# A change to a kernel

A Trainium2 kernel in raw Bass. Each change is traced through the code before it is run; then its result is given, and at the end why.

## The inputs

From the reference program:

~~~python
D_MODEL = 1024
BATCH = 1
SEQ = 256
DEPTH = 1
CHUNK = 64
CONV_WIDTH = 1024
CONV_K = 3
SSM_WIDTH = 512
SSM_GROUP = 16
SSM_GROUPS = SSM_WIDTH // SSM_GROUP
SSM_STATE = 64
DT_MIN = 1e-3
DT_MAX = 1e-1
N_BRANCHES = 2
IN_COLS = 3 * CONV_WIDTH + SSM_WIDTH + N_BRANCHES * D_MODEL
N_EXPERT_GROUPS = 4
EXPERTS_PER_GROUP = 8
N_EXPERTS = N_EXPERT_GROUPS * EXPERTS_PER_GROUP
EXPERT_FF = 512
TOP_K_INNER = 2
EPS = 1e-6
kernel_name = "hybrid_conv_s5_hiermoe_block"
_drawn_inputs = setup_inputs
def setup_inputs(seed: int = 0) -> dict:
    key = jax.random.key(seed)
    ks = jax.random.split(key, 24)
    f32 = jnp.float32
    nrm = lambda k, shape, scale: jax.random.normal(k, shape, f32) * scale
    L_, D = DEPTH, D_MODEL
    G, N, H = SSM_GROUPS, SSM_STATE, SSM_GROUP
    return {
        "x": nrm(ks[0], (BATCH, SEQ, D), 1.0),
        "norm_mix": 1.0 + nrm(ks[1], (L_, D), 0.01),
        "w_in": nrm(ks[2], (L_, D, IN_COLS), D ** -0.5),
        "conv_w": nrm(ks[3], (L_, CONV_K, 1, CONV_WIDTH), CONV_K ** -0.5),
        "conv_b": nrm(ks[4], (L_, CONV_WIDTH), 0.01),
        "w_conv_out": nrm(ks[5], (L_, CONV_WIDTH, D), CONV_WIDTH ** -0.5),
        "ssm_a_re": -0.5 + nrm(ks[6], (L_, G, N), 0.01),
        "ssm_a_im": jnp.pi * jnp.arange(N, dtype=f32)[None, None, :] + nrm(ks[7], (L_, G, N), 0.01),
        "ssm_log_dt": jax.random.uniform(ks[8], (L_, G), f32, math.log(DT_MIN), math.log(DT_MAX)),
        "ssm_b_re": nrm(ks[9], (L_, G, N, H), (2 * H) ** -0.5),
        "ssm_b_im": nrm(ks[10], (L_, G, N, H), (2 * H) ** -0.5),
        "ssm_c_re": nrm(ks[11], (L_, G, H, N), (2 * N) ** -0.5),
        "ssm_c_im": nrm(ks[12], (L_, G, H, N), (2 * N) ** -0.5),
        "ssm_d": nrm(ks[13], (L_, SSM_WIDTH), 1.0),
        "w_glu_a": nrm(ks[14], (L_, SSM_WIDTH, D), SSM_WIDTH ** -0.5),
        "w_glu_b": nrm(ks[15], (L_, SSM_WIDTH, D), SSM_WIDTH ** -0.5),
        "gate_bias": nrm(ks[16], (L_, N_BRANCHES, D), 0.01),
        "w_o": nrm(ks[17], (L_, D, D), D ** -0.5),
        "norm_ffn": 1.0 + nrm(ks[18], (L_, D), 0.01),
        "w_route_group": nrm(ks[19], (L_, D, N_EXPERT_GROUPS), D ** -0.5),
        "b_route_group": nrm(ks[20], (L_, N_EXPERT_GROUPS), 0.01),
        "w_route_expert": nrm(ks[21], (L_, D, N_EXPERTS), D ** -0.5),
        "b_route_expert": nrm(ks[22], (L_, N_EXPERTS), 0.01),
        "w_gate": nrm(jax.random.fold_in(ks[23], 0), (L_, N_EXPERTS, D, EXPERT_FF), D ** -0.5),
        "w_up": nrm(jax.random.fold_in(ks[23], 1), (L_, N_EXPERTS, D, EXPERT_FF), D ** -0.5),
        "w_down": nrm(jax.random.fold_in(ks[23], 2), (L_, N_EXPERTS, EXPERT_FF, D), EXPERT_FF ** -0.5),
        "norm_final": 1.0 + nrm(jax.random.fold_in(ks[23], 3), (D,), 0.01),
    }
def setup_inputs(seed=0):
    import zlib
    import numpy as np
    out = dict(_drawn_inputs(seed))
    spreads = {}
    factors = {'conv_b': 3.541,
     'ssm_a_re': 64.0,
     'ssm_log_dt': 16.452,
     'ssm_b_re': 25.32,
     'ssm_b_im': 17.075,
     'ssm_c_im': 12.059,
     'gate_bias': 8.0,
     'norm_ffn': 2.712,
     'b_route_group': 3.612,
     'b_route_expert': 8.0,
     'norm_final': 34.49,
     'ssm_a_im': 4.196,
     'ssm_c_re': 8.0}
    for name, (base, spread) in spreads.items():
        noise = np.random.default_rng([zlib.crc32(name.encode()), seed]).standard_normal(out[name].shape)
        drawn = base * np.exp(spread * noise) if base else spread * noise
        out[name] = __import__('jax').numpy.asarray(drawn.astype(out[name].dtype))
    for name, factor in factors.items():
        out[name] = (out[name] * factor).astype(out[name].dtype)
    return out
~~~

## The kernel

This version passes the check below. Parts that the changes do not touch are left out, as marked.

~~~python
from contextlib import ExitStack
import concourse.bass as bass
from concourse import mybir
D = 1024
T = 256
P = 128
KD = D // P
TB = T // P
SSM = 512
YB = SSM // P
GROUPS, STATE, GH = 32, 64, 16
ST = GROUPS * STATE // P
NEG, EG, NE = 4, 8, 32
FF = 512
KF = FF // P
EPS = 1e-6
UNIT = 4096
RING = 8
MIX_UNITS = 17
SLOTS = 32
PACK = P // SLOTS
PACKS = NE // PACK
PACK_UNITS = 12
BODY_PACKS = 2
BODY_UNITS = BODY_PACKS * PACK_UNITS
BODIES = PACKS // BODY_PACKS
ROUNDS = T // SLOTS
UNSELECTED = 1.0e4
TWO_PI = 6.283185307179586
PI_HI, PI_MID = 6.28125, 0.0019350051879882812
PI_LO = TWO_PI - PI_HI - PI_MID
ROUNDER = 12582912.0
PI_CLAMP = 3.1415925
EULER = 2.718281828459045
MASKED = -1.0e30
R_GMIX, R_CONVW, R_CONVB, R_GATEB, R_SSMD, R_ARE, R_AIM, N_ROWS = 0, 8, 32, 40, 56, 60, 76, 92
EVEN_BANKS, ODD_BANKS = (0, 1, 4, 5), (2, 3, 6, 7)
N_MAIN = 48
N_LOGITS = NEG + NE
S5_LAG = 2
def mixer_schedule():
    order, step = [], 0
    for g in range(N_MAIN):
        order.append(("main", g))
        if g >= 4 and g % 2 == 0 and step < ST + S5_LAG:
            order.append(("s5", step))
            step += 1
    while step < ST + S5_LAG:
        order.append(("s5", step))
        step += 1
    return order
def block_kernel(nc, x_in, norm_mix, w_in, conv_w, conv_b, w_conv_out, a_re, a_im, log_dt, b_re, b_im,
                 c_re, c_im, ssm_d, w_glu_a, w_glu_b, gate_bias, w_o, norm_ffn, w_rg, b_rg, w_re, b_re_,
                 w_gate, w_up, w_down, norm_final, out):
    f32 = mybir.dt.float32
    i32 = mybir.dt.int32
    bf16 = mybir.dt.bfloat16
    ALU = mybir.AluOpType
    ACT = mybir.ActivationFunctionType
    AX = mybir.AxisListType
    SCHEDULE = mixer_schedule()
    ctx = ExitStack()
    with ctx:
        def sb(name, shape, dt=f32):
            return ctx.enter_context(nc.sbuf_tensor(name, shape, dt))
        def sem(name):
            return ctx.enter_context(nc.semaphore(name))
        ring = sb("ring", [P, RING, UNIT])
        rows = sb("rows", [N_ROWS, P])
        cols = sb("cols", [P, 128])
# ... lines 71 to 92 left out
        def region(name, n):
            flat = sb(name, [P, n])
            def view(at, *shape):
                size = 1
                for d in shape:
                    size *= d
                assert at + size <= n
                names = "abcd"[:len(shape)]
                form = f"p ({' '.join(names)}) -> p {' '.join(names)}"
                return flat[:, at:at + size].rearrange(form, **dict(zip(names, shape)))
            return view
        x_region = region("x_region", UNIT)
        hT = x_region(TB * D, KD, T)
# ... lines 106 to 110 left out
        zb = h2_region(0, 2, ST, 2 * GH)
        zc = h2_region(D, 2, YB, 2, STATE)
        s_sb = h2_region(0, 4, 2, T)
        h2 = h2_region(0, TB, KD, P)
# ... lines 115 to 121 left out
        btmp = z_region(512, 4, ST, GH)
        cld = z_region(1536, 2, YB, STATE)
        z_sb = z_region(0, KD, T)
        xT = z_region(0, KD, P)
        silu = z_region(1024, FF)
        act_sb = z_region(1536, KF, P)
        u_region = region("u_region", D)
        uT = u_region(0, YB, T)
        g_ffn = u_region(0, D)
        y_region = region("y_region", D)
        yT = y_region(0, YB, T)
        g_fin = y_region(0, D)
        conv_region = region("conv_region", 8 * T + 8)
# ... lines 135 to 146 left out
        BT = s5_region(0, YB, 2, P)
        CT = s5_region(1024, 2, YB, P)
# ... lines 149 to 155 left out
        bank = [ctx.enter_context(nc.psum_tensor(f"bank{i}", [P, 512], f32)) for i in range(8)]
        loaded = [sem(f"loaded{i}") for i in range(RING)]
        extra_in = [sem(f"extra_in{i}") for i in range(3)]
        units_used = sem("units_used")
        expert_units = sem("expert_units")
        x_in_s = [sem(f"x_in{i}") for i in range(TB)]
# ... lines 162 to 211 left out
        gb_ready = sem("gb_ready")
        glu_psum = sem("glu_psum")
        glu_sig = sem("glu_sig")
        mixed_ready = sem("mixed_ready")
# ... lines 216 to 221 left out
        lgT_psum = sem("lgT_psum")
        lgT_ready = sem("lgT_ready")
        logits_psum = sem("logits_psum")
        residual_psum = sem("residual_psum")
        group_sum = sem("group_sum")
        weight_ready = sem("weight_ready")
        expin_ready = sem("expin_ready")
        exp_ready = sem("exp_ready")
        member_ready = sem("member_ready")
        rank_psum = sem("rank_psum")
        most_ready = sem("most_ready")
        sel_ready = sem("sel_ready")
        wsel_ready = sem("wsel_ready")
        gather_psum = sem("gather_psum")
        wselT_psum = sem("wselT_psum")
        wselT_ready = sem("wselT_ready")
        xT_act = sem("xT_act")
        xT_dve = sem("xT_dve")
        up_psum = sem("up_psum")
        silu_ready = sem("silu_ready")
        act_ready = sem("act_ready")
        actT_psum = sem("actT_psum")
        actT_ready = sem("actT_ready")
        down_psum = sem("down_psum")
        y_act = sem("y_act")
        y_dve = sem("y_dve")
        slots_moved = sem("slots_moved")
        moe_psum = sem("moe_psum")
        fg_ready = sem("fg_ready")
        out_act = sem("out_act")
        out_dve = sem("out_dve")
        stored = sem("stored")
        EXTRAS = 3
        order = [(MIX_UNITS + i) % RING for i in range(BODY_UNITS)]
        SLOT_OF = [RING, RING + 1] + order[:RING] + [RING + 2] + order[RING:BODY_UNITS - EXTRAS]
        slots = [(ring[:, i, :], loaded[i]) for i in range(RING)]
        slots += list(zip((extra0, extra1, extra2), extra_in))
        MIX_FILLS = [len(range(i, MIX_UNITS, RING)) for i in range(RING)] + [0] * EXTRAS
        def last_in_slot(v):
            earlier = [w for w in range(v) if SLOT_OF[w] == SLOT_OF[v]]
            later = [w for w in range(BODY_UNITS) if SLOT_OF[w] == SLOT_OF[v]]
            return earlier[-1] if earlier else later[-1] - BODY_UNITS
        def mix_slot(u):
            return ring[:, u % RING, :]
        def mix_loaded(eng, u):
            eng.wait_ge(loaded[u % RING], 16 * (u // RING + 1))
        def w8(u):
            return mix_slot(u).rearrange("p (k n) -> p k n", k=KD)
        def w4(u):
            return mix_slot(u).rearrange("p (k n) -> p k n", k=4)
        U_U, U_XBC, U_CO, U_GA, U_GB, U_GLUB, U_GLUA, U_WO = 0, 1, 7, 9, 11, 13, 14, 15
        def psum_half(i):
            return bank[i // 2][:, (i % 2) * T:(i % 2) * T + T]
        def scaled_half(b, h):
            half = slice(512 * h, 512 * h + 512)
            return (h2[:, b, :, 64 * h:64 * h + 64].rearrange("p k q -> p q k"),
                    x_sb[:, b, half].rearrange("p (q k) -> p q k", k=KD),
                    g_ffn[:, half].rearrange("p (q k) -> p q k", k=KD))
        block = ctx.enter_context(nc.Block())
        @block.sync
        def _(sp):
            def in_cols(c0):
                return w_in[0].rearrange("(k p) n -> p k n", p=P)[:, :, c0:c0 + 512]
            xbc = [in_cols(part * D + half * 512) for half in range(2) for part in range(3)]
            co = w_conv_out[0].rearrange("(k p) n -> p k n", p=P)
            wo = w_o[0].rearrange("(k p) n -> p k n", p=P)
            sources = [in_cols(3 * D)] + xbc + [co[:, :, 0:512], co[:, :, 512:D]]
            sources += [in_cols(3 * D + SSM + i * 512) for i in range(4)]
            sources += [w_glu_b[0].rearrange("(k p) n -> p k n", p=P), w_glu_a[0].rearrange("(k p) n -> p k n", p=P)]
            sources += [wo[:, 0:4, :], wo[:, 4:8, :]]
            assert len(sources) == MIX_UNITS
            for r, n, src in ((R_GMIX, KD, norm_mix[0]), (R_CONVW, 3 * KD, conv_w[0].rearrange("a b c -> (a b c)")),
                              (R_CONVB, KD, conv_b[0]), (R_GATEB, 2 * KD, gate_bias[0].rearrange("a c -> (a c)")),
                              (R_SSMD, YB, ssm_d[0]), (R_ARE, ST, a_re[0].rearrange("g n -> (g n)")),
                              (R_AIM, ST, a_im[0].rearrange("g n -> (g n)"))):
                sp.dma_start(rows[r:r + n, :], src.rearrange("(r c) -> r c", c=P)).then_inc(rows_in, 16)
            sp.dma_start(logdt_row[:], log_dt[0:1, :]).then_inc(rows_in, 16)
            for u, src in enumerate(sources):
                if u == 1:
                    for i, part in enumerate((b_re, b_im)):
                        sp.dma_start(bld[:, i], part[0].rearrange("(t g) n h -> (g n) t h", g=2)).then_inc(b_in, 16)
                    for i, part in enumerate((c_re, c_im)):
                        sp.dma_start(cld[:, i], part[0].rearrange("(b g) h n -> (g h) b n", g=8)).then_inc(c_in, 16)
                if u == 5:
                    sp.dma_start(wr[:, :, 0:NEG], w_rg[0].rearrange("(p k) n -> p k n", p=P)).then_inc(route_in, 16)
                    sp.dma_start(wr[:, :, NEG:], w_re[0].rearrange("(p k) n -> p k n", p=P)).then_inc(route_in, 16)
                    sp.dma_start(br[:, 0:NEG], b_rg.to_broadcast([P, NEG])).then_inc(route_in, 16)
                    sp.dma_start(br[:, NEG:], b_re_.to_broadcast([P, NE])).then_inc(route_in, 16)
                if u >= RING:
                    sp.wait_ge(units_used, u - RING + 1)
                sp.dma_start(mix_slot(u).rearrange("p (k n) -> p k n", k=src.shape[1]), src).then_inc(loaded[u % RING], 16)
            gate_v = w_gate[0].rearrange("e (p k) n -> p e (k n)", p=P)
            up_v = w_up[0].rearrange("e (p k) n -> p e (k n)", p=P)
            down_v = w_down[0].rearrange("e (p c) n -> p e (c n)", p=P)
            def load_round(bodies_before):
                with sp.Fori(0, BODIES) as it:
                    for v in range(BODY_UNITS):
                        pk, w = v // PACK_UNITS, v % PACK_UNITS
                        dst, landed = slots[SLOT_OF[v]]
                        first = it * (BODY_PACKS * PACK) + pk * PACK
                        last = last_in_slot(v)
                        if SLOT_OF[v] == RING + 2:
                            sp.wait_ge(residual_psum, 1)
                            sp.wait_ge(h2_ready, TB)
                        elif last < 0 and SLOT_OF[v] < RING:
                            sp.wait_ge(units_used, MIX_UNITS - RING + v - 1)
                        sp.wait_ge(expert_units, (bodies_before + it + 1) * BODY_UNITS + (last + 1))
                        if w < 8:
                            view = gate_v if w % 2 == 0 else up_v
                            src = view[:, bass.ds(first, PACK), (w // 2) * 1024:(w // 2 + 1) * 1024]
                        else:
                            src = down_v[:, bass.ds(first, PACK), (w - 8) * D:(w - 7) * D]
                        sp.dma_start(dst.rearrange("p (e n) -> p e n", e=PACK), src).then_inc(landed, 16)
            sp.wait_ge(s_ready, ST)
            sp.wait_ge(q_used, ST)
            load_round(0)
            sp.wait_ge(most_ready, 1)
            most_r = sp.value_load(most[0:1, 0:1], min_val=0, max_val=T)
            with sp.If(most_r > SLOTS):
                with sp.Fori(1, ROUNDS) as rnd:
                    with sp.If(most_r > rnd * SLOTS):
                        load_round(rnd * BODIES)
            for b, done in ((1, out_dve), (0, out_act)):
                sp.wait_ge(done, 1)
                sp.dma_start(out[0, b * P:(b + 1) * P, :], x_sb[:, b, :]).then_inc(stored, 16)
            sp.wait_ge(stored, 16 * TB)
        @block.gpsimd
        def _(pool):
            steps = [0]
            def link(ins):
                steps[0] += 1
                ins.then_inc(pool_step, 1)
                pool.wait_ge(pool_step, steps[0])
            nc.gpsimd.memset(halfneg[:], -0.5)
            nc.gpsimd.memset(minus_one[:], -1.0)
# ... lines 357 to 396 left out
            def state_sums(t):
                s, sp = s_sb[:, t % 4], sprod[:, t % 2]
                pool.wait_ge(q_ready, t + 1)
                nc.gpsimd.tensor_tensor(s[:, 0, :], s[:, 0, :], sp[:, 1, :], ALU.subtract)
                nc.gpsimd.tensor_tensor(s[:, 1, :], s[:, 1, :], sp[:, 0, :], ALU.add).then_inc(s_ready, 1)
            rotations(0)
            rotations(1)
            for t in range(ST):
                state_sums(t)
                if t % 4 == 3 and t // 4 + 2 < YB:
                    rotations(t // 4 + 2)
            def route_weights():
                pool.wait_ge(exp_ready, 2)
                link(nc.gpsimd.tensor_scalar(rs[:, 10, :], rs[:, 9, :], 1.0, None, ALU.add))
                pool.wait_ge(group_sum, 1)
                link(nc.gpsimd.tensor_tensor(rs[:, 12, :], rs[:, 10, :], rs[:, 11, :], ALU.mult))
                link(nc.gpsimd.tensor_tensor(rs[:, 13, :], rs[:, 12, :], minus_one[:], ALU.pow))
                link(nc.gpsimd.tensor_tensor(rs[:, 14, :], rs[:, 13, :], rs[:, 9, :], ALU.mult))
                pool.wait_ge(member_ready, 1)
                nc.gpsimd.tensor_tensor(rt[:, :, 9, :], rt[:, :, 7, :], rs[:, 13, :].unsqueeze(2).to_broadcast([P, TB, NE]), ALU.mult)
                link(nc.gpsimd.tensor_tensor(rt[:, :, 10, :], rt[:, :, 8, :], rs[:, 14, :].unsqueeze(2).to_broadcast([P, TB, NE]), ALU.mult))
                nc.gpsimd.tensor_tensor(weight, rt[:, :, 9, :], rt[:, :, 10, :], ALU.add).then_inc(weight_ready, 1)
# ... lines 419 to 428 left out
        def _(act):
            steps = [0]
            def link(ins):
                steps[0] += 1
                ins.then_inc(act_step, 1)
                act.wait_ge(act_step, steps[0])
# ... lines 435 to 454 left out
            nc.scalar.activation(s5c[:, 6, :], s5c[:, 4, :], ACT.Sin, scale=0.5).then_inc(sines_ready, 1)
            for n in range(YB):
                act.wait_ge(u_psum, n - n % 2 + 2)
                nc.scalar.activation(uT[:, n, :], psum_half(4 + n), ACT.Copy).then_inc(u_ready, 1)
            act.wait_ge(bt_psum, 1)
            for i in range(2):
                ins = nc.scalar.activation(BT[:, :, i, :], bank[4 + i][:].rearrange("p (b n) -> p b n", b=YB), ACT.Copy)
            ins.then_inc(bt_ready, 1)
            def main(g):
                if g < 24:
                    j = g // 3
                    if g % 3 == 0:
                        act.wait_ge(xbc_psum, g + 1)
                        if j >= 2:
                            act.wait_ge(z_ready, j - 1)
                        nc.scalar.activation(xs[:, j % 2, :], bank[2 * (j % 2)][:, 0:T], ACT.Copy).then_inc(xs_ready, 1)
                elif g < 32:
                    n = g - 24
                    act.wait_ge(ya_psum, n + 1)
                    nc.scalar.activation(mixed[:, n, :], bank[n % 4][:, 0:T], ACT.Copy).then_inc(ya_ready, 1)
                elif g < 40:
                    n = g - 32
                    act.wait_ge(ga_psum, n + 1)
                    if n >= 2:
                        act.wait_ge(ga_used, n - 1)
                    nc.scalar.activation(gate[:, n % 2, :], bank[n % 4][:, 0:T], ACT.Sigmoid,
                                         bias=cols[:, R_GATEB + n:R_GATEB + n + 1]).then_inc(ga_ready, 1)
                else:
                    n = g - 40
                    act.wait_ge(gb_psum, n + 1)
                    nc.scalar.activation(z_sb[:, n, :], bank[n % 4][:, 0:T], ACT.Sigmoid,
                                         bias=cols[:, R_GATEB + KD + n:R_GATEB + KD + n + 1]).then_inc(gb_ready, 1)
            def s5(t):
                if t >= 6 and (t - 6) % 4 == 0:
                    gelu((t - 6) // 4)
                if t == ST + S5_LAG - 1:
                    gelu(YB - 1)
            def gelu(b):
                act.wait_ge(ypre_ready, b + 1)
                nc.scalar.activation(yT[:, b, :], yT[:, b, :], ACT.Gelu_apprx_tanh).then_inc(y_ready, 1)
            for what, n in SCHEDULE:
                main(n) if what == "main" else s5(n)
            act.wait_ge(s_ready, ST)
            act.wait_ge(rot_ready, YB)
            for b in range(TB):
                act.dma_start(x_sb[:, b, :], x_in[0, b * P:(b + 1) * P, :]).then_inc(x_in_s[b], 16)
            act.dma_start(g_ffn, norm_ffn.to_broadcast([P, D])).then_inc(ffn_in, 16)
            act.wait_ge(ga_used, KD)
            for n in range(KD):
                act.wait_ge(glu_psum, 2 * n + 1)
                if n >= 2:
                    act.wait_ge(mixed_ready, n - 1)
                nc.scalar.activation(gate[:, n % 2, :], bank[2 * (n % 2)][:, 0:T], ACT.Sigmoid).then_inc(glu_sig, 1)
            act.wait_ge(glu_psum, 2 * KD)
            act.dma_start(g_fin, norm_final.unsqueeze(0).to_broadcast([P, D])).then_inc(fin_in, 16)
            for b in range(TB):
# ... lines 511 to 520 left out
            for n in range(2):
                act.wait_ge(expin_ready, n + 1)
                if n == 0:
                    ins = nc.scalar.activation(rt[:, :, 1, 0:NEG], rt[:, :, 0, 0:NEG], ACT.Exp)
                else:
                    ins = nc.scalar.activation(rs[:, 9, :], rs[:, 8, :], ACT.Exp)
                ins.then_inc(exp_ready, 1)
            def experts(rnd):
                with act.Fori(0, BODIES) as it:
                    for pk in range(BODY_PACKS):
                        done = rnd * PACKS + it * BODY_PACKS + (pk + 1)
                        act.wait_ge(gather_psum, done * 2 - 1)
                        nc.scalar.activation(xT[:, 0:4, :], bank[6][:].rearrange("p (k s) -> p k s", k=4),
# ... lines 534 to 547 left out
            with act.If(most_r > SLOTS):
                with act.Fori(1, ROUNDS) as rnd:
                    with act.If(most_r > rnd * SLOTS):
                        experts(rnd)
            act.wait_ge(moe_psum, 1)
            for b in range(TB):
# ... lines 554 to 563 left out
        def _(dve):
            steps = [0]
            def link(ins):
                steps[0] += 1
                ins.then_inc(dve_step, 1)
                dve.wait_ge(dve_step, steps[0])
            V = nc.vector
            def mean_square():
                V.tensor_scalar(stat[:, 2:4], stat[:, 0:2], 1.0 / D, EPS, ALU.mult, ALU.add).then_inc(meansq, 1)
# ... lines 573 to 580 left out
            def c(i):
                return s5c[:, i, :]
            V.tensor_tensor(c(1), are, dt_t[:], ALU.mult).then_inc(expo_ready, 1)
            link(V.tensor_tensor(c(3), aim, dt_t[:], ALU.mult))
# ... lines 585 to 633 left out
            def power(i, k, tbl):
                return tbl[:, i, :, k:k + 1]
# ... lines 636 to 670 left out
            def conv(j):
                s = j % 2
                w = [cols[:, R_CONVW + KD * i + j:R_CONVW + KD * i + j + 1] for i in range(3)]
                dve.wait_ge(xs_ready, j + 1)
                dve.wait_ge(xbc_psum, 3 * j + 3)
                link(V.tensor_tensor(v_sb[:, s, 2:T + 2], bank[2 * s + 1][:, T:2 * T], xs[:, s, :], ALU.mult))
                link(V.tensor_scalar(ct[:, 0, :], v_sb[:, s, 2:T + 2], w[2], cols[:, R_CONVB + j:R_CONVB + j + 1],
                                     ALU.mult, ALU.add))
                link(V.scalar_tensor_tensor(ct[:, 1, :], v_sb[:, s, 1:T + 1], w[1], ct[:, 0, :], ALU.mult, ALU.add))
                link(V.scalar_tensor_tensor(ct[:, 0, :], v_sb[:, s, 0:T], w[0], ct[:, 1, :], ALU.mult, ALU.add))
                V.tensor_tensor(z_sb[:, j, :], bank[2 * s + 1][:, 0:T], ct[:, 0, :], ALU.mult).then_inc(z_ready, 1)
                dve.wait_ge(z_ready, j + 1)
# ... lines 683 to 710 left out
            def y_pre(b):
                dve.wait_ge(q_used, 4 * b + 4)
                V.scalar_tensor_tensor(yT[:, b, :], uT[:, b, :], cols[:, R_SSMD + b:R_SSMD + b + 1],
                                       bank[6 + b % 2][:, 0:T], ALU.mult, ALU.add).then_inc(ypre_ready, 1)
            def main(g):
                if g < 24 and g % 3 == 2:
                    conv(g // 3)
                elif 32 <= g < 40:
                    n = g - 32
                    dve.wait_ge(ga_ready, n + 1)
                    V.tensor_tensor(mixed[:, n, :], mixed[:, n, :], gate[:, n % 2, :], ALU.mult).then_inc(ga_used, 1)
            def s5(t):
                if t < ST:
                    s5_step(t)
                if t >= 6 and (t - 6) % 4 == 0:
                    y_pre((t - 6) // 4)
                if t == ST + S5_LAG - 1:
                    y_pre(YB - 1)
            for what, n in SCHEDULE:
                main(n) if what == "main" else s5(n)
            dve.wait_ge(gb_ready, KD)
            dve.wait_ge(ga_used, KD)
            for n in range(KD):
                dve.wait_ge(glu_sig, n + 1)
                dve.wait_ge(glu_psum, 2 * n + 2)
                link(V.tensor_tensor(xs[:, 0, :], bank[2 * (n % 2) + 1][:, 0:T], gate[:, n % 2, :], ALU.mult))
                link(V.tensor_tensor(xs[:, 1, :], xs[:, 0, :], z_sb[:, n, :], ALU.mult))
# ... lines 738 to 753 left out
            def per_token(ap, n):
                return ap.unsqueeze(2).to_broadcast([P, TB, n])
            def over_tokens(ap, n):
                return ap.unsqueeze(1).to_broadcast([P, TB, n])
            def rcol(i, n=NE):
                return rt[:, :, i, 0:n]
            def first_match(hot, values, best, n, tmp):
                link(V.tensor_tensor(tmp, values, per_token(best, n), ALU.is_equal))
                link(V.scalar_tensor_tensor(tmp, tmp, -64.0, over_tokens(iota[:, 0:n], n), ALU.mult, ALU.add))
                link(V.tensor_reduce(rs[:, 15, :], tmp, AX.X, ALU.min))
                link(V.tensor_tensor(hot, tmp, per_token(rs[:, 15, :], n), ALU.is_equal))
# ... lines 765 to 798 left out
            V.tensor_copy(most[:], cnt_f[:]).then_inc(most_ready, 1)
            def experts(rnd):
                with dve.Fori(0, BODIES) as it:
                    for pk in range(BODY_PACKS):
                        done = rnd * PACKS + it * BODY_PACKS + (pk + 1)
                        first = it * (BODY_PACKS * PACK) + pk * PACK
                        shape = [P, TB, PACK, SLOTS]
                        dve.wait_ge(slots_moved, rnd + 1)
                        V.tensor_tensor(sel, slot_no[:].unsqueeze(1).unsqueeze(1).to_broadcast(shape),
                                        rank[:, :, bass.ds(first, PACK)].unsqueeze(3).to_broadcast(shape),
                                        ALU.is_equal).then_inc(sel_ready, 1)
                        dve.wait_ge(sel_ready, done)
                        dve.wait_ge(weight_ready, 1)
                        V.tensor_tensor(wsel, sel,
                                        weight[:, :, bass.ds(first, PACK)].unsqueeze(3).to_broadcast(shape),
                                        ALU.mult).then_inc(wsel_ready, 1)
                        dve.wait_ge(gather_psum, done * 2)
# ... lines 816 to 827 left out
            with dve.If(most_r > SLOTS):
                with dve.Fori(1, ROUNDS) as rnd:
                    with dve.If(most_r > rnd * SLOTS):
                        experts(rnd)
            dve.wait_ge(moe_psum, 1)
            dve.wait_ge(fin_in, 16)
            for n, (b, h) in enumerate(((1, 0), (1, 1), (0, 0), (0, 1))):
                if b == 0:
                    dve.wait_ge(sumsq, 4 + h + 1)
# ... lines 837 to 844 left out
        def _(pe):
            pe.sem_inc(expert_units, BODY_UNITS)
            MM = nc.tensor.matmul
            pe.wait_ge(consts, 1)
# ... lines 849 to 851 left out
            for b in range(TB):
                pe.wait_ge(xn_ready, b + 1)
                for k in range(KD):
                    ins = nc.tensor.transpose(psum_half(8 + k)[:, b * P:(b + 1) * P], xn[:, b, k * P:(k + 1) * P], ident[:])
                    if b == TB - 1:
                        ins.then_inc(hT_psum, 1)
            owed = [0]
            def project(dst, w, n, rhs, done, kn=KD, arrives=None):
                for k in range(kn):
                    if arrives is not None:
                        pe.wait_ge(arrives, k + 1)
                    ins = MM(dst, w[:, k, n * P:(n + 1) * P], rhs[:, k, :], start=k == 0, stop=k == kn - 1)
                    if k == 0 and owed[0]:
                        ins.then_inc(units_used, owed[0])
                        owed[0] = 0
                return ins.then_inc(done, 1)
            mix_loaded(pe, U_U)
            for i, k in enumerate(EVEN_BANKS + ODD_BANKS):
                pe.wait_ge(*((hT_act, i + 1) if i < 4 else (hT_dve, i - 3)))
                ins = MM(psum_half(4), w8(U_U)[:, k, 0:P], hT[:, k, :], start=i == 0, stop=i == KD - 1)
            ins.then_inc(u_psum, 1)
            for n in range(1, YB):
                project(psum_half(4 + n), w8(U_U), n, hT, u_psum)
            owed[0] += 1
            pe.wait_ge(zb_ready, 1)
            for i in range(2):
                for b in range(YB):
                    ins = nc.tensor.transpose(bank[4 + i][:, b * P:(b + 1) * P],
                                              zb[:, i, 4 * b:4 * b + 4, :].rearrange("p t h -> p (t h)"), ident[:])
            ins.then_inc(bt_psum, 1)
            pe.wait_ge(zc_ready, 1)
            for i in range(2):
                for b in range(YB):
                    ins = nc.tensor.transpose(bank[6 + i][:, b * P:(b + 1) * P],
                                              zc[:, i, b].rearrange("p g n -> p (g n)"), ident[:])
            ins.then_inc(bt_psum, 1)
            def main(g):
                if g < 24:
                    j, part = g // 3, g % 3
                    unit = U_XBC + 3 * (j // 4) + part
                    if g == 0:
                        pe.wait_ge(cols_ready, 2)
                    if g == 3:
                        pe.wait_ge(u_ready, YB)
                    if part == 0 and j >= 2:
                        pe.wait_ge(z_ready, j - 1)
                    mix_loaded(pe, unit)
                    s = 2 * (j % 2)
                    dst = (bank[s][:, 0:T], bank[s + 1][:, 0:T], bank[s + 1][:, T:2 * T])[part]
                    project(dst, w8(unit), j % 4, hT, xbc_psum)
                elif g < 32:
                    n = g - 24
                    if n <= 1:
                        pe.wait_ge(z_ready, KD - 1 + n)
                    if n >= 4:
                        pe.wait_ge(ya_ready, n - 3)
                    mix_loaded(pe, U_CO + n // 4)
                    project(bank[n % 4][:, 0:T], w8(U_CO + n // 4), n % 4, z_sb, ya_psum, arrives=z_ready if n == 0 else None)
                elif g < 40:
                    n = g - 32
                    pe.wait_ge(*((ya_ready, n + 5) if n < 4 else (ga_ready, n - 3)))
                    mix_loaded(pe, U_GA + n // 4)
                    project(bank[n % 4][:, 0:T], w8(U_GA + n // 4), n % 4, hT, ga_psum)
                else:
                    n = g - 40
                    pe.wait_ge(*((ga_ready, n + 5) if n < 4 else (gb_ready, n - 3)))
                    mix_loaded(pe, U_GB + n // 4)
                    project(bank[n % 4][:, 0:T], w8(U_GB + n // 4), n % 4, hT, gb_psum)
                if g in (11, 23):
                    owed[0] += 3
                if g >= 24 and g % 4 == 3:
                    owed[0] += 1
            def s5(t):
                if t < ST and t % 2 == 0:
                    b, q = t // 4, t % 4
                    if t == 0:
                        pe.wait_ge(bt_ready, 1)
                        pe.wait_ge(u_ready, YB)
                    if t >= 2:
                        pe.wait_ge(bu_used, t)
                    for i in range(2):
                        for n in range(2):
                            r = slice(32 * (q + n), 32 * (q + n) + 32)
                            ins = MM(bank[4 + n][:, i * T:(i + 1) * T], BT[r, b, i, :], uT[r, b, :],
                                     start=True, stop=True)
                    ins.then_inc(bu_psum, 2)
                if t > S5_LAG and t % 2:
                    t -= S5_LAG + 1
                    b, q = t // 4, t % 4
                    if t == 0:
                        pe.wait_ge(ct_ready, 1)
                    if q == 0 and b >= 2:
                        pe.wait_ge(ypre_ready, b - 1)
                    pe.wait_ge(s_ready, t + 2)
                    for i in range(2):
                        for n in range(2):
                            c = slice(32 * (q + n), 32 * (q + n) + 32)
                            ins = MM(bank[6 + b % 2][c, 0:T], CT[:, i, b, c], s_sb[:, (t + n) % 4, i, :],
                                     start=i == 0, stop=i == 1)
                    ins.then_inc(q_used, 2)
            for what, n in SCHEDULE:
                main(n) if what == "main" else s5(n)
            def project_out(k):
                pe.wait_ge(mixed_ready, k + 1)
                mix_loaded(pe, U_WO + k // 4)
                for b in range(TB):
                    for h in range(2):
                        ins = MM(bank[4 + 2 * b + h][:], mixed[:, k, b * P:(b + 1) * P],
                                 w4(U_WO + k // 4)[:, k % 4, 512 * h:512 * h + 512], start=k == 0, stop=k == KD - 1)
                        if k == KD - 1:
                            ins.then_inc(wo_psum, 1)
            pe.wait_ge(y_ready, YB)
            pe.wait_ge(gb_ready, KD)
            for n in range(KD):
                if n >= 2:
                    pe.wait_ge(mixed_ready, n - 1)
                for i, unit in enumerate((U_GLUB, U_GLUA)):
                    mix_loaded(pe, unit)
                    project(bank[2 * (n % 2) + i][:, 0:T], w4(unit), n, yT, glu_psum, YB)
                if n == KD - 1:
                    pe.wait_ge(glu_psum, 2 * KD)
                    pe.sem_inc(units_used, 3)
                if n >= 1:
                    project_out(n - 1)
            project_out(KD - 1)
            pe.wait_ge(wo_psum, 2 * TB)
            pe.sem_inc(units_used, 1)
            def keep_clock(n):
                for _ in range(n):
                    MM(bank[7][:, 0:P], ident[:], ident[:], start=True, stop=True)
            for b in range(TB):
                pe.wait_ge(xg_pool, b + 1)
                pe.wait_ge(xg_dve, b + 1)
                for k in range(KD):
                    if b == 0 and k % 2 == 0:
                        pe.wait_ge(x2_ready, k // 2 + 1)
                    ins = nc.tensor.transpose(psum_half(8 + k)[:, b * P:(b + 1) * P], h2[:, b, k, :], ident[:])
                    if b == TB - 1:
                        ins.then_inc(h2T_psum, 1)
            pe.wait_ge(route_in, 64)
            for k in range(KD):
                if k in EVEN_BANKS:
                    pe.wait_ge(hT_act, 4 + max(2, EVEN_BANKS.index(k) + 1))
                else:
                    pe.wait_ge(hT_dve, 4 + ODD_BANKS.index(k) + 1)
                ins = MM(bank[4][0:N_LOGITS, 0:T], wr[:, k, :], hT[:, k, :], start=k == 0, stop=k == KD - 1)
            ins.then_inc(lgT_psum, 1)
            for b in range(TB):
                for h in range(2):
                    ins = MM(bank[2 * b + h][:], ident[:], x_sb[:, b, 512 * h:512 * h + 512], start=True, stop=True)
                    if (b, h) == (0, 0):
                        pe.wait_ge(lgT_ready, 1)
                        for c in range(TB):
                            ins = nc.tensor.transpose(bank[4][:, T + c * N_LOGITS:T + (c + 1) * N_LOGITS],
                                                      lgT[:, c * P:(c + 1) * P], ident[0:N_LOGITS, 0:N_LOGITS])
                        ins.then_inc(logits_psum, 1)
            ins.then_inc(residual_psum, 1)
            keep_clock(14)
            pe.wait_ge(member_ready, 1)
            MM(bank[5][:, 0:NE], upper16[:], member[:, 0, :], start=True, stop=True)
            MM(bank[5][:, NE:2 * NE], ones16[:], member[:, 0, :], start=True, stop=False)
            MM(bank[5][:, NE:2 * NE], upper16[:], member[:, 1, :], start=False, stop=True)
            MM(bank[5][:, 2 * NE:3 * NE], ones16[:], member[:, 0, :], start=True, stop=False)
            MM(bank[5][:, 2 * NE:3 * NE], ones16[:], member[:, 1, :], start=False, stop=True).then_inc(rank_psum, 1)
            keep_clock(7)
            def experts(rnd):
                with pe.Fori(0, BODIES) as it:
                    for pk in range(BODY_PACKS):
                        expert_pack(rnd, it, pk)
            def expert_pack(rnd, it, pk):
                done = rnd * PACKS + it * BODY_PACKS + (pk + 1)
                def unit(w):
                    v = pk * PACK_UNITS + w
                    slot = SLOT_OF[v]
                    dst, landed = slots[slot]
                    fills = (rnd * BODIES + it) * SLOT_OF.count(slot) + (MIX_FILLS[slot] + SLOT_OF[:v + 1].count(slot))
                    pe.wait_ge(landed, fills * 16)
                    return dst.rearrange("p (e n) -> p e n", e=PACK)
                pe.wait_ge(sel_ready, done)
                if pk == 0:
                    pe.wait_ge(h2_ready, TB)
                for k in range(KD):
                    for b in range(TB):
                        ins = MM(bank[6 + k // 4][:, (k % 4) * P:(k % 4 + 1) * P], h2[:, b, k, :],
                                 sel[:, b].rearrange("p e s -> p (e s)"), start=b == 0, stop=b == TB - 1)
                    if k % 4 == 3:
                        ins.then_inc(gather_psum, 1)
                pe.wait_ge(wsel_ready, done)
                for b in range(TB):
                    ins = nc.tensor.transpose(bank[5][:, b * P:(b + 1) * P],
                                              wsel[:, b].rearrange("p e s -> p (e s)"), ident[:])
                ins.then_inc(wselT_psum, 1)
                pe.wait_ge(xT_act, done)
                for w in range(8):
                    if w == 1:
                        pe.wait_ge(wselT_ready, done)
                    if w == 4:
                        pe.wait_ge(xT_dve, done)
                    wt = unit(w)
                    for kk in range(2):
                        k = 2 * (w // 2) + kk
                        for e in range(PACK):
                            q = slice(SLOTS * e, SLOTS * e + SLOTS)
                            ins = MM(bank[4 + w % 2][q, :], xT[:, k, q], wt[:, e, 512 * kk:512 * kk + 512],
                                     start=k == 0, stop=k == KD - 1)
                    if w < 7:
                        ins.then_inc(expert_units, 1)
                    else:
                        ins.then_inc(up_psum, 1)
                pe.wait_ge(up_psum, done)
                pe.sem_inc(expert_units, 1)
                pe.wait_ge(act_ready, done)
                for c in range(KF):
# ... lines 1065 to 1067 left out
                for c in range(KF):
                    wt = unit(8 + c)
                    for h in range(2):
                        for e in range(PACK):
# ... lines 1072 to 1074 left out
                    if c < KF - 1:
                        ins.then_inc(expert_units, 1)
                    else:
                        ins.then_inc(down_psum, 1)
                pe.wait_ge(down_psum, done)
                pe.sem_inc(expert_units, 1)
                pe.wait_ge(y_act, done)
                pe.wait_ge(y_dve, done)
# ... lines 1083 to 1089 left out
            with pe.If(most_r > SLOTS):
                with pe.Fori(1, ROUNDS) as rnd:
                    with pe.If(most_r > rnd * SLOTS):
                        experts(rnd)
            MM(bank[4][:, 0:4], ident[:], ident[:, 0:4], start=True, stop=True).then_inc(moe_psum, 1)
_INS = ["x", "norm_mix", "w_in", "conv_w", "conv_b", "w_conv_out", "ssm_a_re", "ssm_a_im", "ssm_log_dt",
        "ssm_b_re", "ssm_b_im", "ssm_c_re", "ssm_c_im", "ssm_d", "w_glu_a", "w_glu_b", "gate_bias", "w_o",
        "norm_ffn", "w_route_group", "b_route_group", "w_route_expert", "b_route_expert", "w_gate", "w_up",
        "w_down", "norm_final"]
def kernel(**inputs):
# ... lines 1100 to 1104 left out
    for name in _INS:
        a = np.ascontiguousarray(inputs[name])
        arrays[f"in_{name}"] = a
        args.append(nc.dram_tensor(f"in_{name}", a.shape, mybir.dt.from_np(a.dtype), kind="ExternalInput").ap())
    args.append(nc.dram_tensor("out_dram", (1, T, D), mybir.dt.float32, kind="ExternalOutput").ap())
    block_kernel(nc, *args)
    r = run_bass_kernel_spmd(nc, [arrays], core_ids=[0])
    return r.results[0]["out_dram"]
~~~

## The check

Each version is built for the chip and then run in the instruction-level simulator with its race detector on. The run must end, and the outputs must be finite and agree with the reference within bounds. A version can fail by a data race, a semaphore race, a deadlock, NaN or inf, wrong values, a read of memory that it has not written, or a refusal by the build. The simulator fills memory that was never written with NaN and refuses most reads of bytes that still belong to an earlier tile. The race detector takes semaphore waits and drains, with what follows from them, as order. Queue order serves between TensorE's matmuls and transposes, except in the row-tile case below; on another engine it does not order a compute instruction's write after an earlier compute instruction's read, whatever the distance. It also counts as data races, when nothing orders them, two engines on one PSUM bank and 32-partition quadrant, reads included; two matmuls from different row tiles of one tiling mode into one bank and quadrant; and two Pool instructions in which different Q7 cores both read or both write the same 16 partitions, the cores being counted from each operand's start partition. A wait on an engine's compute instruction covers its earlier compute instructions. Most reads of SBUF or PSUM bytes last written under another tensor's name are refused, padding included.

## Change 1, to the kernel above

~~~diff
--- before.py
+++ after.py
@@ -252,24 +252,27 @@
         out_dve = sem("out_dve")
         stored = sem("stored")
         EXTRAS = 3
-        order = [(MIX_UNITS + i) % RING for i in range(BODY_UNITS)]
-        SLOT_OF = [RING, RING + 1] + order[:RING] + [RING + 2] + order[RING:BODY_UNITS - EXTRAS]
+        order = [RING, RING + 1] + [(MIX_UNITS + i) % RING for i in range(RING)] + [RING + 2]
+        SLOT_OF = order + order + order[4:4 + BODY_UNITS - 2 * len(order)]
         slots = [(ring[:, i, :], loaded[i]) for i in range(RING)]
         slots += list(zip((extra0, extra1, extra2), extra_in))
-        MIX_FILLS = [len(range(i, MIX_UNITS, RING)) for i in range(RING)] + [0] * EXTRAS
         def last_in_slot(v):
             earlier = [w for w in range(v) if SLOT_OF[w] == SLOT_OF[v]]
             later = [w for w in range(BODY_UNITS) if SLOT_OF[w] == SLOT_OF[v]]
             return earlier[-1] if earlier else later[-1] - BODY_UNITS
         def mix_slot(u):
             return ring[:, u % RING, :]
+        def transfers_to(slot, units):
+            return sum(2 if u in U_GLU else 1 for u in units if u % RING == slot)
         def mix_loaded(eng, u):
-            eng.wait_ge(loaded[u % RING], 16 * (u // RING + 1))
+            eng.wait_ge(loaded[u % RING], 16 * transfers_to(u % RING, range(u + 1)))
         def w8(u):
             return mix_slot(u).rearrange("p (k n) -> p k n", k=KD)
         def w4(u):
             return mix_slot(u).rearrange("p (k n) -> p k n", k=4)
-        U_U, U_XBC, U_CO, U_GA, U_GB, U_GLUB, U_GLUA, U_WO = 0, 1, 7, 9, 11, 13, 14, 15
+        U_U, U_XBC, U_CO, U_GA, U_GB, U_GLU, U_WO = 0, 1, 7, 9, 11, (13, 15), (14, 16)
+        def glu_half(u):
+            return mix_slot(u).rearrange("p (i k n) -> p i k n", i=2, k=4)
         def psum_half(i):
             return bank[i // 2][:, (i % 2) * T:(i % 2) * T + T]
         def scaled_half(b, h):
@@ -287,8 +290,9 @@
             wo = w_o[0].rearrange("(k p) n -> p k n", p=P)
             sources = [in_cols(3 * D)] + xbc + [co[:, :, 0:512], co[:, :, 512:D]]
             sources += [in_cols(3 * D + SSM + i * 512) for i in range(4)]
-            sources += [w_glu_b[0].rearrange("(k p) n -> p k n", p=P), w_glu_a[0].rearrange("(k p) n -> p k n", p=P)]
-            sources += [wo[:, 0:4, :], wo[:, 4:8, :]]
+            glu = [w[0].rearrange("(k p) n -> p k n", p=P) for w in (w_glu_b, w_glu_a)]
+            for h in range(2):
+                sources += [[w[:, :, 512 * h:512 * h + 512] for w in glu], wo[:, 4 * h:4 * h + 4, :]]
             assert len(sources) == MIX_UNITS
             for r, n, src in ((R_GMIX, KD, norm_mix[0]), (R_CONVW, 3 * KD, conv_w[0].rearrange("a b c -> (a b c)")),
                               (R_CONVB, KD, conv_b[0]), (R_GATEB, 2 * KD, gate_bias[0].rearrange("a c -> (a c)")),
@@ -309,7 +313,11 @@
                     sp.dma_start(br[:, NEG:], b_re_.to_broadcast([P, NE])).then_inc(route_in, 16)
                 if u >= RING:
                     sp.wait_ge(units_used, u - RING + 1)
-                sp.dma_start(mix_slot(u).rearrange("p (k n) -> p k n", k=src.shape[1]), src).then_inc(loaded[u % RING], 16)
+                if u in U_GLU:
+                    for i in range(2):
+                        sp.dma_start(glu_half(u)[:, i], src[i]).then_inc(loaded[u % RING], 16)
+                else:
+                    sp.dma_start(mix_slot(u).rearrange("p (k n) -> p k n", k=src.shape[1]), src).then_inc(loaded[u % RING], 16)
             gate_v = w_gate[0].rearrange("e (p k) n -> p e (k n)", p=P)
             up_v = w_up[0].rearrange("e (p k) n -> p e (k n)", p=P)
             down_v = w_down[0].rearrange("e (p c) n -> p e (c n)", p=P)
@@ -320,7 +328,7 @@
                         dst, landed = slots[SLOT_OF[v]]
                         first = it * (BODY_PACKS * PACK) + pk * PACK
                         last = last_in_slot(v)
-                        if SLOT_OF[v] == RING + 2:
+                        if SLOT_OF[v] == RING + 2 and last < 0:
                             sp.wait_ge(residual_psum, 1)
                             sp.wait_ge(h2_ready, TB)
                         elif last < 0 and SLOT_OF[v] < RING:
@@ -953,11 +961,11 @@
                 main(n) if what == "main" else s5(n)
             def project_out(k):
                 pe.wait_ge(mixed_ready, k + 1)
-                mix_loaded(pe, U_WO + k // 4)
+                mix_loaded(pe, U_WO[k // 4])
                 for b in range(TB):
                     for h in range(2):
                         ins = MM(bank[4 + 2 * b + h][:], mixed[:, k, b * P:(b + 1) * P],
-                                 w4(U_WO + k // 4)[:, k % 4, 512 * h:512 * h + 512], start=k == 0, stop=k == KD - 1)
+                                 w4(U_WO[k // 4])[:, k % 4, 512 * h:512 * h + 512], start=k == 0, stop=k == KD - 1)
                         if k == KD - 1:
                             ins.then_inc(wo_psum, 1)
             pe.wait_ge(y_ready, YB)
@@ -965,14 +973,18 @@
             for n in range(KD):
                 if n >= 2:
                     pe.wait_ge(mixed_ready, n - 1)
-                for i, unit in enumerate((U_GLUB, U_GLUA)):
-                    mix_loaded(pe, unit)
-                    project(bank[2 * (n % 2) + i][:, 0:T], w4(unit), n, yT, glu_psum, YB)
+                mix_loaded(pe, U_GLU[n // 4])
+                for i in range(2):
+                    project(bank[2 * (n % 2) + i][:, 0:T], glu_half(U_GLU[n // 4])[:, i], n % 4, yT, glu_psum, YB)
+                if n == 3:
+                    owed[0] += 1
                 if n == KD - 1:
                     pe.wait_ge(glu_psum, 2 * KD)
-                    pe.sem_inc(units_used, 3)
+                    pe.sem_inc(units_used, 1)
                 if n >= 1:
                     project_out(n - 1)
+                if n == 4:
+                    owed[0] += 1
             project_out(KD - 1)
             pe.wait_ge(wo_psum, 2 * TB)
             pe.sem_inc(units_used, 1)
@@ -1024,7 +1036,7 @@
                     v = pk * PACK_UNITS + w
                     slot = SLOT_OF[v]
                     dst, landed = slots[slot]
-                    fills = (rnd * BODIES + it) * SLOT_OF.count(slot) + (MIX_FILLS[slot] + SLOT_OF[:v + 1].count(slot))
+                    fills = (rnd * BODIES + it) * SLOT_OF.count(slot) + (transfers_to(slot, range(MIX_UNITS)) + SLOT_OF[:v + 1].count(slot))
                     pe.wait_ge(landed, fills * 16)
                     return dst.rearrange("p (e n) -> p e n", e=PACK)
                 pe.wait_ge(sel_ready, done)
~~~

### Trace

1. The hunks in order:
 - Slot table: `order`, `SLOT_OF` and `MIX_FILLS` change. Touches the 8 ring slots, extras 8, 9, 10, and semaphores `loaded`, `extra_in`.
 - `transfers_to`, `mix_loaded`, `U_GLU = (13, 15)`, `U_WO = (14, 16)` and `glu_half` are defined.
 - SP `sources`: GLU matrices are cut by output columns into two units, interleaved with the `w_o` halves.
 - SP load loop: two DMAs for a GLU unit, both on `loaded[u % RING]`.
 - `load_round`: the `residual_psum`/`h2_ready` waits apply only when `last < 0`.
 - PE `project_out`: unit index taken from the tuple.
 - PE GLU loop: new weight views, `owed` raised at n = 3 and n = 4, `sem_inc(units_used, 1)` in place of 3.
 - PE `unit(w)`: `fills` uses `transfers_to`.

2. Slot table by hand. `[(MIX_UNITS + i) % RING for i in range(RING)]` is 1,2,3,4,5,6,7,0, so `order` is 8,9,1,2,3,4,5,6,7,0,10, eleven entries. `order[4:4 + 24 - 22]` is 3,4. `SLOT_OF` is therefore v0..10 = 8,9,1,2,3,4,5,6,7,0,10; v11..21 the same again; v22 = 3, v23 = 4. The total is 24, equal to `BODY_UNITS`. Every slot appears twice, slots 3 and 4 three times.

3. Does a refill overwrite a unit still being read? The wait is `expert_units >= (bodies_before + it + 1) * 24 + (last + 1)`, and PE starts with `pe.sem_inc(expert_units, BODY_UNITS)`.
 - Body 0, v = 11 (slot 8): last = 0, wait 25. PE reaches 25 after unit 0.
 - v = 15 (slot 3): last = 4, wait 29, units 0..4 done. v = 22: last = 15, wait 40, units 0..15 done.
 - Body 1, v = 0: last = 11 - 24 = -13, wait 48 - 12 = 36, units 0..11 done. v = 4: last = -2, wait 47. v = 5: last = -1, wait 48.
 - Last body, it = 3, v = 21 (slot 10): last = 10, wait 96 + 11 = 107, which is 24 + 72 + 11.
 Each wait names exactly the previous tenant. PE consumes v in rising order, with the increment on the unit's last matmul or after a wait on `up_psum` or `down_psum`. The down-projection matmul lines are partly left out, but their increments are printed.

4. Can SP block PE for ever? PE on unit v needs fill v; on `expert_units`, SP before fill v needs only `last < v`. At v = 10 SP needs `residual_psum` and `h2_ready`, both produced before PE enters the expert loop. At body 1, v = 4 SP waits for all but the last unit of body 0, whose fills were already issued. No cycle appears.

5. Extra 10 loses the two waits at v = 21. Is that safe? v = 10 has last = 21 - 24 = -3, so it still waits in every body, and v = 21 follows it on the same SP stream. The dropped wait was already passed. The second use of extras 8 and 9 falls inside the span those buffers already served as expert slots: their first fill stays at v = 0 and v = 1, behind `s_ready` and `q_used`. Their allocation lines are left out, but no new byte is claimed.

6. First ring refills in the expert phase: `units_used >= 17 - 8 + v - 1`. v = 2 (slot 1, last mix unit 9) needs 10; v = 6 (slot 5, unit 13) needs 14; v = 7 (slot 6, unit 14) needs 15; v = 8 (slot 7, unit 15) needs 16; v = 9 (slot 0, unit 16) needs 17. Does each count really mean that unit is finished?
 - U_U gives 1, g = 11 and 23 give 3 each, g = 27, 31, 35, 39, 43, 47 give 1 each: 13, the last posted by the first GLU matmul.
 - n = 0..3 read unit 13. `if n == 3: owed[0] += 1` is posted on the first matmul of n = 4, giving 14.
 - `project_out(0..3)` read unit 14; `project_out(3)` runs in n = 4, and only then `if n == 4: owed[0] += 1`. The first matmul of n = 5 posts 15.
 - n = 4..7 read unit 15; after `pe.wait_ge(glu_psum, 2 * KD)` the increment gives 16.
 - After `wo_psum` reaches 4, the last increment gives 17, covering unit 16.
 The Trainium skill's TensorE page states that matmuls start and complete in program order, so a count on a later matmul covers the earlier reads.

7. Could the increments on `units_used` arrive in another order, as a semaphore race? The n = 4 and n = 5 increments sit on PE matmuls. The `sem_inc` at n = 7 runs on the sequencer, but behind the `glu_psum` wait, which only the later n = 7 projections complete. The final one follows `wo_psum`. The sequence 13, 14, 15, 16, 17 is fixed. `project` puts `units_used` on k = 0 and `glu_psum` on k = 3, separate instructions with `kn` = 4.

8. Mixer loading. `assert len(sources) == MIX_UNITS`: 1 + 6 + 2 + 4 + 4 = 17. Unit 13 is [glu_b, glu_a] columns 0:512, 14 is `wo` rows block 0..3, 15 is columns 512:1024, 16 is `wo` 4..7. SP waits `units_used >= u - 7`: u = 13 needs 6 (slot 5's unit 5 done), u = 14 needs 7, u = 15 needs 8, u = 16 needs 9. Counts 7, 8 and 9 are posted at g = 24, 28 and 32, before any GLU read, so no wait circles back.

9. Semaphore counts of loaded units. Slot 5 holds units 5 and 13: unit 5 waits 16, unit 13 waits 16 * 3 = 48. Slot 7 likewise 16 then 48. Slot 6: 16, 32. Slot 0: 16, 32, 48. Two DMAs now fly on one semaphore; the skill's DMA page warns that a partial count over shared in-flight DMAs can pass early. Here the only wait after their issue is the full 48, and the wait at 16 preceded them, because their issue waits on `units_used`. The warning does not bite.

10. Expert fills. `transfers_to(slot, range(17))`: slot 0 gives 3, slots 1, 2, 3, 4, 6 give 2, slots 5 and 7 give 3, extras give 0. Unit v = 6 (slot 5), it = 0: fills = 3 + 1 = 4, wait 64; three transfers plus this one. v = 17: 5. v = 22 (slot 3): 2 + 3 = 5, matching fills at v = 4, 15, 22. it = 1, v = 0: 1 * 2 + 0 + 1 = 3, wait 48 on `extra_in[0]`. All match.

11. Shapes and values. `glu_half(u)` is [128, 2, 4, 512], 4096 elements, the whole slot. The DMA destination `[:, i]` is [128, 4, 512], the source [128, 4, 512]. PE reads `[:, k, (n % 4) * 128 ...]` in unit `U_GLU[n // 4]`: column 512 * (n // 4) + 128 * (n % 4) = 128n, as before. i = 0 is `w_glu_b`, into bank 2 * (n % 2), which ScalarE passes through Sigmoid. n = 7: unit 15, columns 384:512 of the half, global 896:1024. `w4(U_WO[k // 4])[:, k % 4]` picks row block k. PSUM banks and accumulation flags are unchanged.

12. Names: `U_GLU` is assigned before any call to `transfers_to`. The printed lines keep no use of `U_GLUB`, `U_GLUA` or `MIX_FILLS`. The matmul operand is a plain SBUF slice with contiguous columns, legal for TensorE.

13. Weighing: no fault was found. The riskiest new access is the refill of slot 6 at v = 7 over `w_o` half 0, closed by `if n == 4: owed[0] += 1` standing after `project_out(n - 1)`. Next comes the doubled count on slots 5 and 7, closed by `transfers_to` in both `mix_loaded` and `fills`. The forecast is that the version passes.

Verdict before the run: it passes the check (chance of passing: 93 in 100).

### Result

The version passed the check.

## Why change 1 passed

A near version deadlocked:

~~~text
DeadlockException: Deadlock detected!
simulate(): machine quiescent with 43 timeline(s) still parked — deadlock:
  core 0 I-1623: parked on SemWait { wait: SyncWait { sync_type: semaphore, id: 198, ant_name: Some("down_psum"), wait_mode: sem_ge_reg, wait_value: None, wait_reg: Some("DVE_tmp_1604") }, receive_overhead_ns: 7 }
  core 0 I-168: parked on SemWait { wait: SyncWait { sync_type: semaphore, id: 111, ant_name: Some("units_used"), wait_mode: sem_ge_imm, wait_value: Some(17), wait_reg: None }, receive_overhead_ns: 0 }
[cut]
~~~

From that version to this one:

~~~diff
--- before.py
+++ after.py
@@ -977,6 +977,9 @@
                 for i in range(2):
                     project(bank[2 * (n % 2) + i][:, 0:T], glu_half(U_GLU[n // 4])[:, i], n % 4, yT, glu_psum, YB)
-                if n % 4 == 3:
+                if n == 3:
                     owed[0] += 1
+                if n == KD - 1:
+                    pe.wait_ge(glu_psum, 2 * KD)
+                    pe.sem_inc(units_used, 1)
                 if n >= 1:
                     project_out(n - 1)
~~~

Most fragile is the `units_used` total. The code's rule: SP, before the first ring refills, needs `MIX_UNITS - RING + v - 1`, which is 17 at v = 9 (slot 0). So each of the 17 mixer units must be posted, none before its last read.

`project` posts `owed[0]` only on its k = 0 matmul. The last GLU projection is n = 7; `project_out` calls `MM` directly and posts nothing owed. This version reaches 13 at the first GLU matmul, 14 at n = 4 and 15 at n = 5. Then `if n == KD - 1:` waits for `glu_psum` and runs `pe.sem_inc(units_used, 1)` for 16, and the increment after `wo_psum` makes 17.

The near version used `if n % 4 == 3:`. At n = 7 it raised `owed[0]` with no projection left to post it, and had no `sem_inc` there. Its total stops at 16. The message shows I-168 parked on `units_used` with `wait_value: Some(17)`, which matches v = 9. That unit is a down-projection unit of pack 0, so PE likely stops on its load. `down_psum` is then never raised, and I-1623, waiting through a DVE register, is the consequence. PE's own wait falls in the cut part.

The trace in hindsight. Step 6 decided it: it recounted 13, 14, 15, 16, 17 and tied 16 to the increment after `pe.wait_ge(glu_psum, 2 * KD)`, the line the near version lacked.

Step 9 is false in one phrase, "the only wait after their issue is the full 48": `unit(w)` later waits on the same semaphores, for example 64 at v = 6 on slot 5, as step 10 itself says. This is harmless, since that fill is issued only after the 48 wait was passed.

Step 4 goes beyond the printed lines in saying that `h2_ready` is produced before PE enters the expert loop: PE itself waits for it inside the loop, at `if pk == 0:`, and the lines that raise it are left out. Only `residual_psum` is shown to be posted before the loop.

Step 5 rested partly on left-out allocation lines for the extra buffers. The pass settles for the simulator that their second use and the doubled transfers meet no race there; it shows nothing about the chip.

To carry over. When a change moves the release of a buffer onto a later instruction, check that such an instruction still follows the last use, and recount the total against the largest wait; here an increment owed after the final `project` call is lost.
